# A change to a kernel

A Trainium2 kernel in raw Bass. Each change is traced through the code before it is run; then its result is given, and at the end why.

## The inputs

From the reference program:

~~~python
D_MODEL = 1024
BATCH = 1
SEQ = 256
DEPTH = 1
CHUNK = 64
CONV_DIM = D_MODEL // 2
CONV_WIDTH = 3
ATTN_HEADS = 8
HEAD_DIM = 64
ATTN_DIM = ATTN_HEADS * HEAD_DIM
Q_BLOCK = 128
IN_SPLITS = (CONV_DIM, CONV_DIM, CONV_DIM, ATTN_DIM, ATTN_DIM, ATTN_DIM, ATTN_HEADS, D_MODEL, D_MODEL)
IN_COLS = sum(IN_SPLITS)
N_EXPERTS = 32
TOP_K = 4
D_FF = D_MODEL
SWIGLU_ALPHA = 1.702
SWIGLU_LIMIT = 7.0
ROUTE_BLOCK = 256
RMS_EPS = 1e-5
kernel_name = "hybrid_gated_conv_fox_moe_block"
_drawn_inputs = setup_inputs
def setup_inputs(seed: int = 0) -> dict:
    key = jax.random.key(seed)
    ks = jax.random.split(key, 16)
    f32 = jnp.float32
    nrm = lambda k, shp, s: jax.random.normal(k, shp, f32) * s
    return {
        "x": nrm(ks[0], (BATCH, SEQ, D_MODEL), 1.0),
        "g_mix": 1.0 + nrm(ks[1], (D_MODEL,), 0.02),
        "w_in": nrm(ks[2], (D_MODEL, IN_COLS), D_MODEL ** -0.5),
        "conv_w": nrm(ks[3], (CONV_WIDTH, CONV_DIM), CONV_WIDTH ** -0.5),
        "b_f": 3.0 + nrm(ks[4], (ATTN_HEADS,), 0.5),
        "w_conv_o": nrm(ks[5], (CONV_DIM, D_MODEL), CONV_DIM ** -0.5),
        "w_attn_o": nrm(ks[6], (ATTN_DIM, D_MODEL), ATTN_DIM ** -0.5),
        "w_out": nrm(ks[7], (D_MODEL, D_MODEL), D_MODEL ** -0.5),
        "g_ffn": 1.0 + nrm(ks[8], (D_MODEL,), 0.02),
        "w_router": nrm(ks[9], (D_MODEL, N_EXPERTS), D_MODEL ** -0.5),
        "b_router": nrm(ks[10], (N_EXPERTS,), 0.01),
        "w_gate_up": nrm(ks[11], (N_EXPERTS, D_MODEL, 2 * D_FF), D_MODEL ** -0.5),
        "b_gate_up": nrm(ks[12], (N_EXPERTS, 2 * D_FF), 0.01),
        "w_down": nrm(ks[13], (N_EXPERTS, D_FF, D_MODEL), D_FF ** -0.5),
        "b_down": nrm(ks[14], (N_EXPERTS, D_MODEL), 0.01),
        "g_final": 1.0 + nrm(ks[15], (D_MODEL,), 0.02),
    }
def setup_inputs(seed=0):
    import zlib
    import numpy as np
    out = dict(_drawn_inputs(seed))
    spreads = {}
    factors = {'b_gate_up': 8.0, 'b_down': 8.0, 'g_final': 2.861}
    for name, (base, spread) in spreads.items():
        noise = np.random.default_rng([zlib.crc32(name.encode()), seed]).standard_normal(out[name].shape)
        drawn = base * np.exp(spread * noise) if base else spread * noise
        out[name] = __import__('jax').numpy.asarray(drawn.astype(out[name].dtype))
    for name, factor in factors.items():
        out[name] = (out[name] * factor).astype(out[name].dtype)
    return out
~~~

## The kernel

This version passes the check below. Parts that the changes do not touch are left out, as marked.

~~~python
from contextlib import ExitStack
import concourse.bass as bass
from concourse import mybir
P = 128
D = 1024
SEQ = 256
NT = SEQ // P
KD = D // P
CONV = 512
HEADS = 8
HD = 64
ATT = HEADS * HD
E = 32
TOPK = 4
# ... lines 15 to 17 left out
EPS = 1e-5
NSLOT = 16
SLOT = 2048
CAP = 64
USED = 64
# ... lines 23 to 26 left out
XCOLS = XTASKS + 2
TCOLS = E + XCOLS
# ... lines 29 to 41 left out
AX = mybir.AxisListType
GROUPS = [("q", 0, 1536), ("k", 0, 2048), ("v", 0, 2560), ("cc", 0, 512), ("cx", 0, 1024), ("cb", 0, 0),
# ... lines 44 to 51 left out
NSPLIT = 3
HEAD_0, HEAD_STEP = 24, 3
CUMSUM_AT = 18
def group(kind, half=0):
    return [(k, h) for k, h, _ in GROUPS].index((kind, half))
def last_chunk(g):
    return max(c for c in range(NCHUNK) if CHUNKS[c][0] == g)
def use_of(c):
    g, k = CHUNKS[c]
    kind = GROUPS[g][0]
    return PROJ_USE[kind] + k // 2 if kind in PROJ_USE else 2 * g + k // 4
def chunks_done(u):
# ... lines 64 to 71 stand in the diff
        def sem(name):
            return ctx.enter_context(nc.semaphore(name))
        ps = [ctx.enter_context(nc.psum_tensor(f"ps{i}", [P, 512], F32)) for i in range(8)]
        KB = 1024
        arena = sb("arena", [P, 201 * KB // 4])
        base = nc.sbuf_base - 201 * KB
# ... lines 78 to 83 left out
        def at(name, where, off, shape, dt=F32):
            return nc.alloc_sbuf_tensor_at(name, shape, dt, offset=place[where] + off)
        ring = at("ring", "ring", 0, [P, NSLOT, SLOT])
        x_res = at("x_res", "x", 0, [P, NT, D])
        h_tok = at("h_tok", "h", 0, [P, NT, D])
        w_high = [at("w_high0", "w", 0, [P, 512], F32R)] + \
            [at(f"w_high{i}", "h", 4 * KB * (i - 1), [P, 512], F32R) for i in (1, 2)]
        w_low = [at("w_low0", "w", 2 * KB, [P, 512], F32R)] + \
# ... lines 92 to 98 stand in the diff
        v_tok = at("v_tok", "v", 0, [P, NT, ATT])
        cc = at("cc", "cc", 0, [P, 4, SEQ])
        u_pad = at("u_pad", "u", 0, [P, 4, SEQ + 2])
        zT = [at("zT0", "cc", 0, [P, 4, SEQ], F32R), at("zT1", "u", 0, [P, 4, SEQ], F32R)]
        g_mix_b = at("g_mix_b", "gc", 0, [P, D])
        conv_s = at("conv_s", "gc", 0, [P, 4, SEQ])
        conv_t = at("conv_t", "gc", 4 * KB, [P, 4, SEQ])
        gate_c = at("gate_c", "gc", 0, [P, KD, SEQ])
        gate_a = at("gate_a", "ga", 0, [P, KD, SEQ])
        square0 = at("square0", "ga", 0, [P, 512])
        square1 = at("square1", "u", 0, [P, 512])
        square2 = at("square2", "cc", 0, [P, 512])
        s_sb = [at(f"s_sb{t}", "ga", KB * t, [P, SEQ]) for t in range(NT)]
        p_sb = [at(f"p_sb{t}", "ga", 2 * KB + KB * t, [P, SEQ]) for t in range(NT)]
# ... lines 113 to 118 stand in the diff
        eg4 = at("eg4", "qk", 3 * KB, [P, NT * TOPK, E])
        xsT = [at(f"xsT{i}", "hT", 4 * KB * i, [P, KD, P]) for i in range(2)]
        pick = at("pick", "hT", 8 * KB, [P, NT, P])
        pickg = at("pickg", "hT", 9 * KB, [P, NT, P])
        bsel = [at(f"bsel{i}", "hT", 10 * KB + 512 * i, [P, P]) for i in range(2)]
        table = at("table", "hT", 11 * KB, [P, NT, 2, TCOLS])
        chosen_x = at("chosen_x", "hT", 14 * KB, [P, NT, E])
        act_T = at("act_T", "qk", 0, [P, 512])
        ys = [at(f"ys{h}", "qk", 2 * KB + 2 * KB * h, [P, 512]) for h in range(2)]
# ... lines 128 to 137 left out
        back = [at(f"back{i}", "u", KB * i, [P, SEQ]) for i in range(2)]
# ... lines 139 to 141 left out
        ident = sb("ident", [P, P])
# ... lines 143 to 148 left out
        slot_f = sb("slot_f", [P, CAP]) if USED < CAP else iota_f
# ... lines 150 to 152 left out
        w_fl = sb("w_fl", [P, KD, HEADS])
        fl_high = sb("fl_high", [P, KD, HEADS], F32R)
        fl_low = sb("fl_low", [P, KD, HEADS], F32R)
# ... lines 156 to 161 stand in the diff
        fa = sb("fa", [P, NT, HEADS])
        logf = sb("logf", [P, NT, HEADS])
        c_q = sb("c_q", [P, NT, HEADS])
        neg_c = at("neg_c", "ga", 5 * KB + 512, [HEADS, SEQ])
# ... lines 166 to 168 left out
        top8 = sb("top8", [P, NT, 8])
        idx8 = sb("idx8", [P, NT, 8], U32)
        idxf = sb("idxf", [P, NT, TOPK])
        topn = sb("topn", [P, NT])
        gexp = sb("gexp", [P, NT, TOPK])
        gsum = sb("gsum", [P, NT])
        grec = sb("grec", [P, NT])
        gate4 = sb("gate4", [P, NT, TOPK])
# ... lines 177 to 185 left out
        col_now = sb("col_now", [P, NT, 2, 2])
# ... lines 187 to 198 left out
        bank_read_v = sem("bank_read_v")
        conv_ready = sem("conv_ready")
        pv_done = sem("pv_done")
        gffn_loaded = sem("gffn_loaded")
        chunk_used = sem("chunk_used")
        wrt_loaded = sem("wrt_loaded")
# ... lines 205 to 210 left out
        squares_summed = sem("squares_summed")
        sumsq_ready = sem("sumsq_ready")
        root_ready = sem("root_ready")
        high_ready = sem("high_ready")
        bank_read_s = sem("bank_read_s")
        h_turned = sem("h_turned")
# ... lines 217 to 225 left out
        forget_ln = sem("forget_ln")
        negmax_ready = sem("negmax_ready")
        probs_turned = sem("probs_turned")
# ... lines 229 to 235 stand in the diff
        xsT_ready = sem("xsT_ready")
        back_turned = sem("back_turned")
        back_ready = sem("back_ready")
# ... lines 239 to 243 left out
        ys_ready = sem("ys_ready")
        logits_ready = sem("logits_ready")
# ... lines 246 to 251 left out
        cumsum_ready = sem("cumsum_ready")
        cumsum_read = sem("cumsum_read")
        scores_ready = sem("scores_ready")
# ... lines 255 to 261 stand in the diff
        rank_ready = sem("rank_ready")
        pick_step = sem("pick_step")
        pick_ready = sem("pick_ready")
        chosen_kept = sem("chosen_kept")
        gu_read = sem("gu_read")
# ... lines 267 to 272 left out
        routeT_ready = sem("routeT_ready")
        xbase_ready = sem("xbase_ready")
        xtasks_ready = sem("xtasks_ready")
# ... lines 276 to 282 stand in the diff
        gu_k = w_gate_up.rearrange("e (k p) n -> e p k n", p=P)
        dn_k = w_down.rearrange("e (k p) n -> e p k n", p=P)
# ... lines 285 to 303 left out
        def _(sp):
            for t in range(NT):
                sp.dma_start(x_res[:, t, :], x[0, P * t:P * t + P, :]).then_inc(x_loaded[t], 16)
# ... lines 307 to 310 left out
            def wait_for_slot(it, j, i):
# ... lines 312 to 315 left out
                elif use in (7, TASK_USES - 1):
                    sp.wait_ge(gu_ready if use == 7 else down_ready, it * TPB + (task + 1))
                else:
                    sp.wait_ge(slot_freed, it * (TPB * FREED) + (FREED * task + use + (use < 7)))
            def stream_task(e, it, j):
                for i in range(TASK_USES):
                    u = MIXER_USES + TASK_USES * j + i
                    wait_for_slot(it, j, i)
# ... lines 324 to 340 left out
            for t in range(NT):
                sp.wait_ge(final_ready, t + 1)
                sp.dma_start(out[0, P * t:P * t + P, :], h_tok[:, t, :]).then_inc(out_stored, 16)
            sp.wait_ge(out_stored, 16 * NT)
        @block.gpsimd
        def _(pool):
            n = [0]
            def step(ins):
                n[0] += 1
                ins.then_inc(pool_step, 1)
                pool.wait_ge(pool_step, n[0])
# ... lines 352 to 382 left out
            for m in range(4):
                if m % 2 == 0:
                    pool.wait_ge(bank_read_v, banks_read(group("cx"), m // 2, False))
                step(pool.tensor_scalar(conv_s[:, m, :], u_pad[:, m, 0:SEQ], taps[:, 0, m:m + 1], None, ALU.mult))
                for j in (1, 2):
                    step(pool.tensor_scalar(conv_t[:, m, :], u_pad[:, m, j:j + SEQ], taps[:, j, m:m + 1], None, ALU.mult))
                    step(pool.tensor_tensor(conv_s[:, m, :], conv_s[:, m, :], conv_t[:, m, :], ALU.add))
                pool.nop().then_inc(conv_ready, 1)
            pool.wait_ge(pv_done, HEADS)
            pool.dma_start(g_ffn_b[:, :], g_ffn.rearrange("(a n) -> a n", a=1).broadcast_to([P, D]))\
# ... lines 393 to 405 stand in the diff
                return vector.rearrange("(a n) -> a n", a=1).broadcast_to([P, n])
            act.dma_start(g_mix_b[:, :], spread(g_mix, D)).then_inc(gmix_loaded, 16)
            act.dma_start(w_fl[:, :, :], w_in_k[:, :, FORGET_COL:FORGET_COL + HEADS]).then_inc(small_loaded, 16)
            act.dma_start(bf_b[:, :], spread(b_f, HEADS)).then_inc(small_loaded, 16)
            act.dma_start(taps[:, :, :], conv_w).then_inc(small_loaded, 16)
            act.dma_start(br_b[:, :], spread(b_router, E)).then_inc(small_loaded, 16)
            def load_table(func, i):
                if i == 0:
                    act.wait_ge(warm_made, 1)
                act.activation(warm[:, 1 + i:2 + i], warm[:, 0:1], func)
            def squares(which, t, half, scratch):
                done = 4 * which + (2 * t + half if which != 1 else 2 * half + t)
                if done:
                    act.wait_ge(squares_summed, done)
                act.activation(scratch[:, :], x_res[:, t, 512 * half:512 * half + 512], ACT.Square,
                               accum_out=ss[:, which, t, half:half + 1]).then_inc(squares_summed, 1)
            def root(which, t):
                act.wait_ge(sumsq_ready, NT * which + t + 1)
                act.activation(rstd[:, which, t:t + 1], rstd[:, which, t:t + 1], ACT.Sqrt, scale=1.0 / D)\
                   .then_inc(root_ready, 1)
            def high_part(c):
# ... lines 427 to 429 left out
                if c >= NSPLIT:
                    act.wait_ge(chunk_used, c - NSPLIT + 1)
                act.copy(w_high[c % NSPLIT][:, :], chunk_in_ring(c)).then_inc(high_ready, 1)
            def read_bank(g, b):
                kind, half, _ = GROUPS[g]
                act.wait_ge(chunk_used, last_chunk(g) + 1)
# ... lines 436 to 455 left out
            for i in range(4):
                act.wait_ge(h_turned, i + 1)
                t, kk = i // 2, i % 2
# ... lines 459 to 461 left out
            act.copy(fl_high[:, :, :], w_fl[:, :, :]).then_inc(fl_high_ready, 1)
            load_table(ACT.Ln, 1)
            for c in range(NCHUNK + NSPLIT + 1):
                if c < NCHUNK:
                    high_part(c)
                for g, (kind, half, _) in enumerate(GROUPS):
                    if c != last_chunk(g) + NSPLIT:
                        continue
                    if kind in BY_SCALAR:
                        if kind == "gc" and half == 0:
                            act.wait_ge(zlow_ready, 2)
                            load_table(ACT.Sigmoid, 2)
                        if kind == "gc" and half == 1:
                            act.wait_ge(conv_ready, 4)
                        if kind == "ga" and half == 0:
# ... lines 477 to 482 stand in the diff
                            act.copy(zT[0][:, 2 * b:2 * b + 2, :], conv_s[:, 2 * b:2 * b + 2, :]).then_inc(zhigh_ready, 1)
                    if kind == "ya":
                        for b in range(2):
                            m = 4 * half + 2 * b
                            act.wait_ge(merged_ready, 2 * half + b + 1)
                            act.copy(mT[0][:, m:m + 2, :], gate_c[:, m:m + 2, :]).then_inc(mhigh_ready, 1)
                    if kind == "x":
# ... lines 490 to 495 stand in the diff
                    act.wait_ge(forget_exp1, 1)
                    act.activation(fa[:, :, :], fa[:, :, :], ACT.Ln).then_inc(forget_ln, 1)
                h, off = divmod(c - HEAD_0 - NSPLIT, HEAD_STEP)
# ... lines 499 to 507 left out
                if off == 0 and 0 <= h < HEADS:
# ... lines 509 to 511 left out
                    act.copy(pT_sb[:, :], ps[6][:, 0:3 * P]).then_inc(probsT_ready, 1)
                h, off = divmod(c - HEAD_0 - NSPLIT - 9, HEAD_STEP)
# ... lines 514 to 537 stand in the diff
            def task(n, pair, parity, b):
                act.wait_ge(glu_clamped, n + 1)
                act.activation(sig[:, :], glu[:, :], ACT.Sigmoid, scale=ALPHA).then_inc(sigmoid_ready, 1)
                copy_gathered(pair + 1, 1 - parity, b)
                act.wait_ge(act_turned, n + 1)
                act.copy(act_T[:, :], ps[7][:, :]).then_inc(actT_ready, 1)
                act.wait_ge(down_ready, n + 1)
                act.copy(ys[0][64 * b:64 * b + 64, :], ps[7][0:64, :]).then_inc(ys_ready, 1)
                act.copy(ys[1][64 * b:64 * b + 64, :], ps[7][64:128, :]).then_inc(ys_ready, 1)
                if b == 0:
                    copy_back(pair + 1, 1 - parity)
# ... lines 549 to 557 stand in the diff
                    body(it)
            act.wait_ge(plan_ready, 1)
# ... lines 560 to 570 left out
        def _(dve):
            n = [0]
            def step(ins):
                n[0] += 1
                ins.then_inc(dve_step, 1)
                dve.wait_ge(dve_step, n[0])
            def norm(which, t, gain, done):
                dve.wait_ge(squares_summed, 4 * which + (2 * t + 2 if which != 1 else 4))
                dve.scalar_tensor_tensor(out=rstd[:, which, t:t + 1], in0=ss[:, which, t, 0:1], scalar=EPS * D,
                                         in1=ss[:, which, t, 1:2], op0=ALU.add, op1=ALU.add).then_inc(sumsq_ready, 1)
                dve.wait_ge(root_ready, NT * which + t + 1)
                step(dve.reciprocal(rstd[:, which, t:t + 1], rstd[:, which, t:t + 1]))
                dve.scalar_tensor_tensor(out=h_tok[:, t, :], in0=x_res[:, t, :], scalar=rstd[:, which, t:t + 1],
                                         in1=gain[:, :], op0=ALU.mult, op1=ALU.mult).then_inc(done, 1)
# ... lines 585 to 588 left out
            def read_bank(g, b):
                kind, half, _ = GROUPS[g]
                dve.wait_ge(chunk_used, last_chunk(g) + 1)
# ... lines 592 to 596 left out
                elif kind == "cx":
                    dve.wait_ge(bank_read_s, banks_read(group("cc"), b, True))
                    ins = dve.tensor_tensor(u_pad[:, m:m + 2, 2:2 + SEQ], two, cc[:, m:m + 2, :], ALU.mult)
                elif kind == "cb":
                    dve.wait_ge(conv_ready, m + 2)
                    dve.tensor_tensor(conv_s[:, m:m + 2, :], two, conv_s[:, m:m + 2, :], ALU.mult).then_inc(z_ready, 1)
# ... lines 603 to 608 left out
                elif kind == "yc":
                    dve.wait_ge(bank_read_s, banks_read(group("gc", half), b, True))
                    ins = dve.tensor_tensor(gate_c[:, m:m + 2, :], two, gate_c[:, m:m + 2, :], ALU.mult)
                elif kind == "ya":
                    dve.wait_ge(bank_read_s, banks_read(group("ga", half), b, True))
# ... lines 614 to 617 left out
                ins.then_inc(bank_read_v, 1)
                if kind == "ya":
                    dve.wait_ge(bank_read_v, banks_read(g, b, False))
# ... lines 621 to 629 left out
            for i in range(4):
                dve.wait_ge(hT_high, i + 1)
                t, kk = i // 2, i % 2
                k4 = slice(4 * kk, 4 * kk + 4)
                dve.tensor_tensor(hT[1][:, k4, P * t:P * t + P], ps[4 + i][:, :].rearrange("p (k n) -> p k n", k=4),
                                  hT[0][:, k4, P * t:P * t + P].bitcast(F32), ALU.subtract).then_inc(hT_low, 1)
# ... lines 636 to 638 left out
            for c in range(NCHUNK + NSPLIT + 1):
# ... lines 640 to 645 left out
                if c == last_chunk(0) + NSPLIT:
# ... lines 647 to 653 left out
                    dve.tensor_scalar(fa[:, :, :], fa[:, :, :], 1.0, None, ALU.add).then_inc(forget_exp1, 1)
# ... lines 655 to 657 left out
                if c == CUMSUM_AT + NSPLIT:
                    dve.wait_ge(cumsum_ready, 1)
                    dve.tensor_copy(c_q[:, :, :], ps[7][:, 16:32].rearrange("p (t h) -> p t h", t=NT)).then_inc(cumsum_read, 1)
                    dve.tensor_scalar(neg_c[:, :], ps[7][0:HEADS, 64:64 + SEQ], -1.0, None, ALU.mult).then_inc(cumsum_read, 1)
# ... lines 662 to 675 left out
                if off == 0 and 0 <= h < HEADS:
                    for t in range(NT):
                        u, w = NT * h + t, P * (t + 1)
                        dve.wait_ge(exp_ready, u + 1)
                        step(dve.reciprocal(prec[:, t:t + 1], psum_row[:, t:t + 1]))
                        dve.tensor_scalar(p_sb[t][:, 0:w], p_sb[t][:, 0:w], prec[:, t:t + 1], None, ALU.mult)\
                           .then_inc(probs_ready, 1)
                h, off = divmod(c - HEAD_0 - NSPLIT - 9, HEAD_STEP)
                if off == 0 and 0 <= h < HEADS and h % 2 == 1:
# ... lines 685 to 709 stand in the diff
            step(dve.tensor_tensor(eq4[:, :, :], iota_f[:, 0:E].rearrange("p (a e) -> p a e", a=1).broadcast_to([P, eight, E]),
                                   idxf[:, :, :].rearrange("p t (k a) -> p (t k) a", a=1).broadcast_to([P, eight, E]),
# ... lines 712 to 751 stand in the diff
                dve.tensor_scalar(lin[:, :], ps[5][:, :], LIMIT, -LIMIT, ALU.min, ALU.max).then_inc(gu_read, 1)
                dve.wait_ge(sigmoid_ready, n_task + 1)
                dve.tensor_tensor(swi[:, :], glu[:, :], sig[:, :], ALU.mult).then_inc(swi_ready, 1)
                dve.wait_ge(swi_ready, n_task + 1)
                dve.wait_ge(gu_read, n_task + 2)
                dve.scalar_tensor_tensor(out=act_sb[:, :], in0=lin[:, :], scalar=1.0, in1=swi[:, :], op0=ALU.add, op1=ALU.mult)\
                   .then_inc(act_ready, 1)
            def body(it):
                for q in range(TPB // 2):
# ... lines 761 to 767 stand in the diff
                body(it)
            dve.wait_ge(counts_ready, 1)
            step(dve.tensor_scalar(xneed[:, :], iota_f[0:E, 1:1 + XROUNDS], float(USED), None, ALU.mult))
            step(dve.tensor_scalar(xneed[:, :], xneed[:, :], ps[6][0:E, 128:129], None, ALU.is_lt))
            dve.tensor_reduce(xcount[:, :], xneed[:, :], AX.X, ALU.add).then_inc(xcount_ready, 1)
# ... lines 773 to 782 left out
            dve.scalar_tensor_tensor(out=xst[:, :], in0=xst[:, :], scalar=float(USED), in1=tasks[0:E, E:TCOLS],
                                     op0=ALU.mult, op1=ALU.mult).then_inc(xtasks_ready, 1)
# ... lines 785 to 796 left out
            dve.engine_nop().then_inc(table_ready, 1)
# ... lines 798 to 815 left out
        def _(pe):
            def turn_h(t, ready):
                pe.wait_ge(ready, t + 1)
                for kk in range(2):
                    for k in range(4):
                        c = P * (4 * kk + k)
                        ins = pe.transpose(ps[4 + 2 * t + kk][:, P * k:P * k + P], h_tok[:, t, c:c + P], ident[:, :])
                    ins.then_inc(h_turned, 1)
            def products(c):
                g, k = CHUNKS[c]
                kind = GROUPS[g][0]
                if k == 0 and g >= 2:
                    by_scalar = GROUPS[g - 2][0] in BY_SCALAR
                    pe.wait_ge(bank_read_s if by_scalar else bank_read_v, banks_read(g - 2, 1, by_scalar))
# ... lines 830 to 838 left out
                else:
                    for m in range(4):
                        bank = group_bank(g, m // 2)[:, SEQ * (m % 2):SEQ * (m % 2) + SEQ]
# ... lines 842 to 856 left out
            def turn_probs(h):
# ... lines 858 to 862 left out
                pe.transpose(ps[6][:, 2 * P:3 * P], p_sb[1][:, P:2 * P], ident[:, :]).then_inc(probs_turned, 1)
            def values(h):
# ... lines 865 to 867 left out
                lo = HD * (h % 2)
                pe.matmul(ps[7][lo:lo + HD, 0:SEQ], v_tok[:, 0, HD * h:HD * h + HD], pT_sb[:, 0:SEQ],
# ... lines 870 to 875 stand in the diff
            pe.wait_ge(hT_low, 4)
            for c in range(NCHUNK):
                g, k = CHUNKS[c]
                kind, half, _ = GROUPS[g]
                if kind == "yc" and half == 0 and k % 2 == 0:
                    pe.wait_ge(zlow_ready, k // 2 + 1)
                if kind == "ya" and half == 0:
                    pe.wait_ge(olow_ready, k + 1)
# ... lines 884 to 889 stand in the diff
                        for k in range(KD):
                            high, low = (part[:, k, P * t:P * t + P] for part in hT)
                            for i, (a, w) in enumerate(((high, fl_high), (high, fl_low), (low, fl_high))):
                                ins = pe.matmul(ps[7][:, HEADS * t:HEADS * t + HEADS], a, w[:, k, :],
                                                start=(k == 0 and i == 0), stop=(k == KD - 1 and i == 2))
# ... lines 895 to 906 left out
                if off == 0 and 0 <= h < HEADS:
                    if h == 0:
                        pe.wait_ge(cumsum_read, 2)
                        pe.wait_ge(bank_read_v, banks_read(group("q"), 1, False))
                        pe.wait_ge(bank_read_s, banks_read(group("k"), 1, True))
# ... lines 912 to 916 left out
                if off == 0 and 0 <= h < HEADS:
                    if h == 0:
# ... lines 919 to 946 stand in the diff
            def combine(parity):
# ... lines 948 to 957 stand in the diff
                        u -= 1
                        pe.wait_ge(slot_loaded[u % NSLOT], it * (16 * TPB * TASK_USES // NSLOT) + 16 * (u // NSLOT + 1))
                        lhsT, rows = xsT[parity][:, k - 1, stationary], ring[:, u % NSLOT, :]
                    for g in range(4):
                        bank, lo = ps[4 + g // 2], 64 * (g % 2)
                        ins = pe.matmul(bank[lo:lo + 64, :], lhsT, rows[:, 512 * g:512 * g + 512],
                                        start=(k == 0), stop=(k == KD))
                    if k > 0:
                        ins.then_inc(slot_freed if k < KD else gu_ready, 1)
            def down(it, j):
                for k in range(KD):
                    u = MIXER_USES + TASK_USES * j + 8 + k // 2
                    if k % 2 == 0:
                        pe.wait_ge(slot_loaded[u % NSLOT], it * (16 * TPB * TASK_USES // NSLOT) + 16 * (u // NSLOT + 1))
                    lo = P * (k % 4) + 64 * (k // 4)
                    w = in_slot(u, 2)[:, k % 2, :]
                    for half in range(2):
                        ins = pe.matmul(ps[7][64 * half:64 * half + 64, :], act_T[:, lo:lo + 64],
                                        w[:, 512 * half:512 * half + 512], start=(k == 0), stop=(k == KD - 1))
                    if k % 2 == 1:
                        ins.then_inc(slot_freed if k < KD - 1 else down_ready, 1)
            def body(it):
# ... lines 980 to 989 stand in the diff
                    pe.wait_ge(ys_ready, task * 2 + 2)
                    if b == 0:
                        combine(1 - q)
                    pe.wait_ge(act_ready, task + 1)
                    for c in range(4):
                        ins = pe.transpose(ps[7][:, P * c:P * c + P], act_sb[:, P * c:P * c + P], ident[:, :])
                    ins.then_inc(act_turned, 1)
                    pe.wait_ge(actT_ready, task + 1)
# ... lines 998 to 1015 stand in the diff
                body(it)
            pe.wait_ge(xsT_ready, BODIES // 2 * TPB + 2)
            pe.wait_ge(ys_ready, BODIES // 2 * TPB * 2 + 2)
# ... lines 1019 to 1044 left out
            with pe.Fori(BODIES // 2, BODIES) as it:
                body(it)
            pe.wait_ge(plan_ready, 1)
            bodies = pe.value_load(plan_i[0:1, XCOLS:XCOLS + 1], min_val=0, max_val=XBODIES)
            with pe.If(bodies > 0):
                with pe.Fori(0, bodies) as xt:
                    body(xt + BODIES)
# ... lines 1052 to 1059 stand in the diff
    from concourse.bass_utils import run_bass_kernel_spmd as _run
# ... lines 1061 to 1067 stand in the diff
        arrays[f"in_{name}"] = a
        args.append(nc.dram_tensor(f"in_{name}", a.shape, mybir.dt.from_np(a.dtype), kind="ExternalInput").ap())
    args.append(nc.dram_tensor("out_0", (1, SEQ, D), F32, kind="ExternalOutput").ap())
    build(nc, *args)
    r = _run(nc, [arrays], core_ids=[0])
    return r.results[0]["out_0"]
~~~

## The check

Each version is built for the chip and then run in the instruction-level simulator with its race detector on. The run must end, and the outputs must be finite and agree with the reference within bounds. A version can fail by a data race, a semaphore race, a deadlock, NaN or inf, wrong values, a read of memory that it has not written, or a refusal by the build. The simulator fills memory that was never written with NaN and refuses most reads of bytes that still belong to an earlier tile.

## Change 1, to the kernel above

~~~diff
--- before.py
+++ after.py
@@ -64,8 +64,8 @@
     return max(c for c in range(NCHUNK) if use_of(c) == u) + 1
 def banks_read(g, b, by_scalar):
     return 2 * sum((k in BY_SCALAR) == by_scalar for k, _, _ in GROUPS[:g]) + b + 1
-def build(nc, x, g_mix, w_in, conv_w, b_f, w_conv_o, w_attn_o, w_out, g_ffn, w_router, b_router,
-          w_gate_up, b_gate_up, w_down, b_down, g_final, out):
+def build(nc, x, g_mix, w_in, conv_w, b_f, w_conv_o, w_attn_o, w_out, g_ffn, g_ffn_cols, w_router,
+          b_router, w_gate_up, b_gate_up, w_down, b_down, g_final, out):
     with ExitStack() as ctx:
         def sb(name, shape, dt=F32):
             return ctx.enter_context(nc.sbuf_tensor(name, shape, dt))
@@ -92,7 +92,6 @@
             [at(f"w_low{i}", "h", 4 * KB * (i - 1) + 2 * KB, [P, 512], F32R) for i in (1, 2)]
         hT = [at(f"hT{i}", "hT", 8 * KB * i, [P, KD, SEQ], F32R) for i in range(2)]
         mT = [at(f"mT{i}", "hT", 8 * KB * i, [P, KD, SEQ], F32R) for i in range(2)]
-        h2T = at("h2T", "hT", 0, [P, KD, SEQ])
         qT = at("qT", "qk", 0, [P, 4, SEQ])
         kT = at("kT", "qk", 4 * KB, [P, 4, SEQ])
         oT = [at(f"oT{i}", "qk", 4 * KB * i, [P, 4, SEQ], F32R) for i in range(2)]
@@ -113,6 +112,7 @@
         pT_sb = at("pT_sb", "ga", 4 * KB, [P, 3 * P])
         g_ffn_b = at("g_ffn_b", "v", 0, [P, D])
         w_rt = at("w_rt", "u", 3 * KB, [P, KD, E])
+        x2T = [at("x2T0", "qk", 4 * KB, [P, 4, SEQ]), at("x2T1", "cc", 0, [P, 4, SEQ])]
         logits = at("logits", "qk", 0, [P, NT, E])
         chosen = at("chosen", "qk", KB, [P, NT, E])
         eq4 = at("eq4", "qk", 2 * KB, [P, NT * TOPK, E])
@@ -156,6 +156,7 @@
         taps = sb("taps", [P, 3, 4])
         bf_b = sb("bf_b", [P, HEADS])
         br_b = sb("br_b", [P, E])
+        g_ffn_col = sb("g_ffn_col", [P, KD])
         ss = sb("ss", [P, 3, NT, 2])
         rstd = sb("rstd", [P, 3, NT])
         fz = sb("fz", [P, NT, HEADS])
@@ -229,7 +230,11 @@
         exp_ready = sem("exp_ready")
         probsT_ready = sem("probsT_ready")
         ohigh_ready = sem("ohigh_ready")
-        h2T_by_scalar = sem("h2T_by_scalar")
+        x2_turned = sem("x2_turned")
+        x2T_by_scalar = sem("x2T_by_scalar")
+        rstd_ready = sem("rstd_ready")
+        h2_scaled = sem("h2_scaled")
+        h2_by_pool = sem("h2_by_pool")
         top_ready = sem("top_ready")
         gexp_ready = sem("gexp_ready")
         gathered = sem("gathered")
@@ -255,7 +260,7 @@
         scores_read = sem("scores_read")
         probs_ready = sem("probs_ready")
         olow_ready = sem("olow_ready")
-        h2T_by_vector = sem("h2T_by_vector")
+        x2T_by_vector = sem("x2T_by_vector")
         cleared = sem("cleared")
         index_ready = sem("index_ready")
         chosen_ready = sem("chosen_ready")
@@ -276,7 +281,9 @@
         plan_turned = sem("plan_turned")
         table_ready = sem("table_ready")
         combined = sem("combined")
-        h2_ready = sem("h2_ready")
+        h2_by_vector = sem("h2_by_vector")
+        sel_ready = sem("sel_ready")
+        router_ready = sem("router_ready")
         w_in_k = w_in.rearrange("(k p) n -> p k n", p=P)
         proj = {"yc": w_conv_o.rearrange("(k p) n -> p k n", p=P), "ya": w_attn_o.rearrange("(k p) n -> p k n", p=P),
                 "x": w_out.rearrange("(k p) n -> p k n", p=P)}
@@ -393,13 +400,25 @@
                 .then_inc(gffn_loaded, 16)
             pool.wait_ge(chunk_used, last_chunk(group("yc", 1)) + 1)
             pool.dma_start(w_rt[:, :, :], w_router.rearrange("(k p) n -> p k n", p=P)).then_inc(wrt_loaded, 16)
+            pool.dma_start(g_ffn_col[:, :], g_ffn_cols).then_inc(wrt_loaded, 16)
             pool.wait_ge(merged_ready, 4)
             step(pool.memset(bias_gu[:, :], 0.0))
             pool.dma_start(bias_gu[0:E, :], b_gate_up).then_inc(bgu_loaded, 16)
+            pool.wait_ge(wrt_loaded, 16 * 2)
+            pool.tensor_tensor(w_rt[:, :, :], w_rt[:, :, :], g_ffn_col[:, :].rearrange("p (k a) -> p k a", a=1)
+                               .broadcast_to([P, KD, E]), ALU.mult).then_inc(router_ready, 1)
             pool.wait_ge(mlow_ready, 4)
             pool.dma_start(bias_down[:, :], b_down).then_inc(bdown_loaded, 16)
             pool.dma_start(g_final_b[:, :], g_final.rearrange("(a n) -> a n", a=1).broadcast_to([P, D]))\
                 .then_inc(gfinal_loaded, 16)
+            pool.wait_ge(squares_summed, 2 * NT * 2)
+            pool.memset(back[1][:, :], 0.0).then_inc(cleared, 1)
+            for b in range(2):
+                pool.memset(bsel[b][:, :], 0.0).then_inc(cleared, 1)
+            pool.memset(table[:, :, :, E:TCOLS], 0.0).then_inc(cleared, 1)
+            pool.wait_ge(gffn_loaded, 16)
+            pool.wait_ge(h2_scaled, 1)
+            pool.tensor_tensor(h_tok[:, NT - 1, :], h_tok[:, NT - 1, :], g_ffn_b[:, :], ALU.mult).then_inc(h2_by_pool, 1)
         @block.scalar
         def _(act):
             def spread(vector, n):
@@ -477,6 +496,8 @@
                             act.wait_ge(pv_done, HEADS)
                         for b in range(2):
                             read_bank(g, b)
+                        if kind == "ga" and half == 1:
+                            load_table(ACT.Sqrt, 3)
                     if kind == "cb":
                         for b in range(2):
                             act.wait_ge(z_ready, b + 1)
@@ -490,6 +511,11 @@
                         for t in range(NT):
                             act.wait_ge(bank_read_v, banks_read(g, t, False))
                             squares(1, t, half, square1)
+                if c == last_chunk(group("x", 0)) + 4 + NSPLIT:
+                    for t in range(NT):
+                        act.wait_ge(x2_turned, t + 1)
+                        act.copy(x2T[0][:, :, P * t:P * t + P], ps[4 + t][:, :].rearrange("p (k n) -> p k n", k=4))\
+                           .then_inc(x2T_by_scalar, 1)
                 if c == last_chunk(0) + NSPLIT:
                     act.wait_ge(forget_abs, 1)
                     act.activation(fa[:, :, :], fa[:, :, :], ACT.Exp, scale=-1.0).then_inc(forget_exp, 1)
@@ -514,24 +540,21 @@
                 if off == 0 and 0 <= h < HEADS and h % 2 == 1:
                     act.wait_ge(pv_done, h + 1)
                     act.copy(oT[0][:, h // 2, :], ps[7][:, 0:SEQ]).then_inc(ohigh_ready, 1)
-            load_table(ACT.Sqrt, 3)
             for t in range(NT):
                 root(1, t)
+            act.wait_ge(rstd_ready, 1)
+            act.activation(h_tok[:, NT - 1, :], x_res[:, NT - 1, :], ACT.Copy, scale=rstd[:, 1, NT - 1:NT])\
+               .then_inc(h2_scaled, 1)
             load_table(ACT.Exp, 4)
-            for i in (0, 2):
-                act.wait_ge(h_turned, 4 + i + 1)
-                t, kk = i // 2, i % 2
-                act.copy(h2T[:, 4 * kk:4 * kk + 4, P * t:P * t + P],
-                         ps[4 + i][:, :].rearrange("p (k n) -> p k n", k=4)).then_inc(h2T_by_scalar, 1)
-            for t in range(NT):
-                act.wait_ge(top_ready, t + 1)
+            for t in range(NT):
+                act.wait_ge(top_ready, 1)
                 act.activation(gexp[:, t, :], top8[:, t, 0:TOPK], ACT.Exp, bias=topn[:, t:t + 1],
                                accum_out=gsum[:, t:t + 1]).then_inc(gexp_ready, 1)
             load_table(ACT.Sigmoid, 5)
-            def copy_gathered(pair, parity, half):
+            def copy_gathered(pair, parity, half, bank=ps[6]):
                 act.wait_ge(gathered, pair * 2 + half + 1)
                 act.copy(xsT[parity][:, 4 * half:4 * half + 4, :],
-                         ps[6][:, :].rearrange("p (k n) -> p k n", k=4)).then_inc(xsT_ready, 1)
+                         bank[:, :].rearrange("p (k n) -> p k n", k=4)).then_inc(xsT_ready, 1)
             def copy_back(pair, parity):
                 act.wait_ge(back_turned, pair + 1)
                 act.copy(back[parity][:, :], ps[6][:, 0:SEQ]).then_inc(back_ready, 1)
@@ -549,9 +572,8 @@
             def body(it):
                 for j in range(TPB):
                     task(it * TPB + j, it * (TPB // 2) + j // 2, j // 2, j % 2)
-            act.wait_ge(logits_ready, 1)
             for half in range(2):
-                copy_gathered(0, 0, half)
+                copy_gathered(0, 0, half, ps[6 + half])
             copy_back(0, 0)
             for half_of_bodies in range(2):
                 with act.Fori(BODIES // 2 * half_of_bodies, BODIES // 2 * (half_of_bodies + 1)) as it:
@@ -685,25 +707,27 @@
                     dve.wait_ge(ohigh_ready, h // 2 + 1)
                     dve.tensor_tensor(oT[1][:, h // 2, :], ps[7][:, 0:SEQ], oT[0][:, h // 2, :].bitcast(F32),
                                       ALU.subtract).then_inc(olow_ready, 1)
-            dve.wait_ge(gffn_loaded, 16)
-            for t in range(NT):
-                norm(1, t, g_ffn_b, h2_ready)
-            for i in (1, 3):
-                dve.wait_ge(h_turned, 4 + i + 1)
-                t, kk = i // 2, i % 2
-                dve.tensor_copy(h2T[:, 4 * kk:4 * kk + 4, P * t:P * t + P],
-                                ps[4 + i][:, :].rearrange("p (k n) -> p k n", k=4)).then_inc(h2T_by_vector, 1)
-            dve.memset(back[1][:, :], 0.0).then_inc(cleared, 1)
-            for b in range(2):
-                dve.memset(bsel[b][:, :], 0.0).then_inc(cleared, 1)
-            dve.memset(table[:, :, :, E:TCOLS], 0.0).then_inc(cleared, 1)
-            dve.wait_ge(logits_ready, 1)
-            step(dve.tensor_tensor(logits[:, :, :], ps[7][:, 0:NT * E].rearrange("p (t e) -> p t e", t=NT),
-                                   br_b[:, :].rearrange("p (a e) -> p a e", a=1).broadcast_to([P, NT, E]), ALU.add))
-            for t in range(NT):
-                step(dve.max(top8[:, t, :], logits[:, t, :]))
-                dve.tensor_scalar(topn[:, t:t + 1], top8[:, t, 0:1], -1.0, None, ALU.mult).then_inc(top_ready, 1)
+            for t in range(NT):
+                dve.wait_ge(x2_turned, NT + t + 1)
+                dve.tensor_copy(x2T[1][:, :, P * t:P * t + P], ps[4 + t][:, :].rearrange("p (k n) -> p k n", k=4))\
+                   .then_inc(x2T_by_vector, 1)
+            dve.wait_ge(squares_summed, 2 * NT * 2)
+            for t in range(NT):
+                dve.scalar_tensor_tensor(out=rstd[:, 1, t:t + 1], in0=ss[:, 1, t, 0:1], scalar=EPS * D,
+                                         in1=ss[:, 1, t, 1:2], op0=ALU.add, op1=ALU.add).then_inc(sumsq_ready, 1)
+            dve.wait_ge(root_ready, 2 * NT)
+            dve.reciprocal(rstd[:, 1, :], rstd[:, 1, :]).then_inc(rstd_ready, 1)
+            dve.wait_ge(rstd_ready, 1)
+            for t in range(NT):
+                dve.wait_ge(logits_ready, t + 1)
+                ins = dve.scalar_tensor_tensor(out=logits[:, t, :], in0=ps[7][:, E * t:E * t + E], scalar=rstd[:, 1, t:t + 1],
+                                               in1=br_b[:, :], op0=ALU.mult, op1=ALU.add)
+            step(ins)
+            dve.max(top8[:, 0, :], logits[:, 0, :])
+            step(dve.max(top8[:, 1, :], logits[:, 1, :]))
+            for t in range(NT):
                 dve.max_index(idx8[:, t, :], top8[:, t, :], logits[:, t, :]).then_inc(index_ready, 1)
+            dve.tensor_scalar(topn[:, :], top8[:, :, 0], -1.0, None, ALU.mult).then_inc(top_ready, 1)
             dve.wait_ge(index_ready, NT)
             step(dve.tensor_copy(idxf[:, :, :], idx8[:, :, 0:TOPK]))
             eight = NT * TOPK
@@ -712,40 +736,48 @@
                                    ALU.is_equal))
             dve.tensor_reduce(chosen[:, :, :], eq4[:, :, :].rearrange("p (t k) e -> p t e k", t=NT), AX.X, ALU.add)\
                .then_inc(chosen_ready, 1)
-            dve.wait_ge(gexp_ready, NT)
-            step(dve.reciprocal(grec[:, :], gsum[:, :]))
-            for t in range(NT):
-                step(dve.tensor_scalar(gate4[:, t, :], gexp[:, t, :], grec[:, t:t + 1], None, ALU.mult))
-            step(dve.tensor_tensor(eg4[:, :, :], eq4[:, :, :], gate4[:, :, :].rearrange("p t (k a) -> p (t k) a", a=1)
-                                   .broadcast_to([P, eight, E]), ALU.mult))
-            step(dve.tensor_reduce(table[:, :, 1, 0:E], eg4[:, :, :].rearrange("p (t k) e -> p t e k", t=NT), AX.X, ALU.add))
+            dve.wait_ge(gffn_loaded, 16)
+            for t in range(NT - 1):
+                dve.scalar_tensor_tensor(out=h_tok[:, t, :], in0=x_res[:, t, :], scalar=rstd[:, 1, t:t + 1],
+                                         in1=g_ffn_b[:, :], op0=ALU.mult, op1=ALU.mult).then_inc(h2_by_vector, 1)
             dve.wait_ge(rank_ready, 1)
             step(dve.scalar_tensor_tensor(out=table[:, :, 0, 0:E], in0=ps[6][:, 0:NT * E].rearrange("p (t e) -> p t e", t=NT),
                                           scalar=1.0, in1=chosen[:, :, :], op0=ALU.add, op1=ALU.mult))
             step(dve.tensor_scalar(table[:, :, 0, 0:E], table[:, :, 0, 0:E], -1.0, None, ALU.add))
-            dve.wait_ge(cleared, 4)
-            def make_pick(pair, parity):
-                def own(ins, i):
-                    ins.then_inc(pick_step, 1)
-                    dve.wait_ge(pick_step, pair * (1 + 2 * NT) + i)
-                own(dve.tensor_copy(col_now[:, :, :, :], table[:, :, :, bass.ds(pair * 2, 2)]), 1)
-                slots = slot_f[:, :].rearrange("p (a s) -> p a s", a=1).broadcast_to([P, 2, CAP])
+            slots = slot_f[:, :].rearrange("p (a s) -> p a s", a=1).broadcast_to([P, 2, CAP])
+            def columns(pair, c, i):
+                dve.tensor_copy(col_now[:, :, c, :], table[:, :, c, bass.ds(pair * 2, 2)]).then_inc(pick_step, 1)
+                dve.wait_ge(pick_step, pair * 2 + i)
+                return [col_now[:, t, c, :].rearrange("p (b a) -> p b a", a=1).broadcast_to([P, 2, CAP]) for t in range(NT)]
+            def make_pick(pair):
+                for t, rank_b in enumerate(columns(pair, 0, 1)):
+                    ins = dve.tensor_tensor(pick[:, t, :].rearrange("p (b s) -> p b s", b=2), slots, rank_b, ALU.is_equal)
+                ins.then_inc(pick_ready, 1)
+            def make_back(pair, parity):
+                gates = columns(pair, 1, 2)
+                dve.wait_ge(pick_ready, pair + 1)
                 for t in range(NT):
-                    rank_b, gate_b = (col_now[:, t, c, :].rearrange("p (b a) -> p b a", a=1).broadcast_to([P, 2, CAP])
-                                      for c in range(2))
-                    own(dve.tensor_tensor(pick[:, t, :].rearrange("p (b s) -> p b s", b=2), slots, rank_b,
-                                          ALU.is_equal), 2 + 2 * t)
-                    own(dve.tensor_tensor(pickg[:, t, :].rearrange("p (b s) -> p b s", b=2),
-                                          pick[:, t, :].rearrange("p (b s) -> p b s", b=2), gate_b, ALU.mult), 3 + 2 * t)
+                    dve.tensor_tensor(pickg[:, t, :].rearrange("p (b s) -> p b s", b=2),
+                                      pick[:, t, :].rearrange("p (b s) -> p b s", b=2), gates[t], ALU.mult)
                 dve.tensor_copy(bsel[parity][0:E, :].rearrange("p (b s) -> p b s", b=2),
                                 tasks[0:E, bass.ds(pair * 2, 2)].rearrange("p (b a) -> p b a", a=1)
-                                .broadcast_to([E, 2, CAP])).then_inc(pick_ready, 1)
-            make_pick(0, 0)
+                                .broadcast_to([E, 2, CAP])).then_inc(sel_ready, 1)
+            make_pick(0)
+            dve.wait_ge(gexp_ready, NT)
+            step(dve.reciprocal(grec[:, :], gsum[:, :]))
+            for t in range(NT):
+                ins = dve.tensor_scalar(gate4[:, t, :], gexp[:, t, :], grec[:, t:t + 1], None, ALU.mult)
+            step(ins)
+            step(dve.tensor_tensor(eg4[:, :, :], eq4[:, :, :], gate4[:, :, :].rearrange("p t (k a) -> p (t k) a", a=1)
+                                   .broadcast_to([P, eight, E]), ALU.mult))
+            step(dve.tensor_reduce(table[:, :, 1, 0:E], eg4[:, :, :].rearrange("p (t k) e -> p t e k", t=NT), AX.X, ALU.add))
+            dve.wait_ge(cleared, 4)
+            make_back(0, 0)
             dve.tensor_copy(chosen_x[:, :, :], chosen[:, :, :]).then_inc(chosen_kept, 1)
             dve.wait_ge(chosen_kept, 1)
+            dve.engine_nop().then_inc(gu_read, 1)
             for b in range(2):
                 dve.memset(ys[b][:, :], 0.0).then_inc(ys_ready, 1)
-            dve.engine_nop().then_inc(gu_read, 1)
             def task(n_task):
                 dve.wait_ge(gu_ready, n_task + 1)
                 dve.tensor_scalar(glu[:, :], ps[4][:, :], LIMIT, None, ALU.min).then_inc(glu_clamped, 1)
@@ -761,7 +793,8 @@
                     pair = it * (TPB // 2) + q
                     dve.wait_ge(gathered, pair * 2 + 2)
                     dve.wait_ge(back_turned, pair + 1)
-                    make_pick(pair + 1, 1 - q)
+                    make_pick(pair + 1)
+                    make_back(pair + 1, 1 - q)
                     for b in range(2):
                         task(it * TPB + 2 * q + b)
             with dve.Fori(0, BODIES // 2) as it:
@@ -870,6 +903,17 @@
                           start=True, stop=False, skip_group_check=True)
                 pe.matmul(ps[7][lo:lo + HD, P:SEQ], v_tok[:, 1, HD * h:HD * h + HD], pT_sb[:, SEQ:3 * P],
                           start=False, stop=True, skip_group_check=True).then_inc(pv_done, 1)
+            def turn_x2(t, half):
+                pe.wait_ge(bank_read_v, banks_read(group("x", half), t, False))
+                for k in range(4):
+                    c = P * (4 * half + k)
+                    ins = pe.transpose(ps[4 + t][:, P * k:P * k + P], x_res[:, t, c:c + P], ident[:, :])
+                ins.then_inc(x2_turned, 1)
+            def logits_part(t, half):
+                for k in range(4):
+                    ins = pe.matmul(ps[7][:, E * t:E * t + E], x2T[half][:, k, P * t:P * t + P], w_rt[:, 4 * half + k, :],
+                                    start=(half == 0 and t == 0 and k == 0), stop=False, skip_group_check=True)
+                return ins
             pe.wait_ge(consts_made, 1)
             for t in range(NT):
                 turn_h(t, h_ready)
@@ -884,6 +928,14 @@
                 if kind == "x" and half == 0 and k % 2 == 0:
                     pe.wait_ge(mlow_ready, k // 2 + 1)
                 products(c)
+                if c == last_chunk(group("x", 0)) + 4:
+                    for t in range(NT):
+                        turn_x2(t, 0)
+                if c == last_chunk(group("x", 0)) + 7:
+                    pe.wait_ge(x2T_by_scalar, NT)
+                    pe.wait_ge(router_ready, 1)
+                    for t in range(NT):
+                        logits_part(t, 0)
                 if c == last_chunk(0):
                     pe.wait_ge(fl_low_ready, 1)
                     for t in range(NT):
@@ -919,28 +971,24 @@
                         pe.wait_ge(bank_read_s, banks_read(group("v"), 1, True))
                     values(h)
             for t in range(NT):
-                turn_h(t, h2_ready)
-            pe.wait_ge(h2T_by_scalar, 2)
-            pe.wait_ge(h2T_by_vector, 2)
-            pe.wait_ge(wrt_loaded, 16)
-            for t in range(NT):
-                for k in range(KD):
-                    ins = pe.matmul(ps[7][:, E * t:E * t + E], h2T[:, k, P * t:P * t + P], w_rt[:, k, :],
-                                    start=(k == 0), stop=(k == KD - 1))
-            ins.then_inc(logits_ready, 1)
+                turn_x2(t, 1)
+            for t in range(NT):
+                pe.wait_ge(x2T_by_vector, t + 1)
+                logits_part(t, 1).then_inc(logits_ready, 1)
             pe.wait_ge(chosen_ready, 1)
             pe.matmul(ps[6][:, 0:E], below[:, :], chosen[:, 0, :], start=True, stop=True)
             pe.matmul(ps[6][:, E:2 * E], ones[:, :], chosen[:, 0, :], start=True, stop=False)
             pe.matmul(ps[6][:, E:2 * E], below[:, :], chosen[:, 1, :], start=False, stop=True).then_inc(rank_ready, 1)
-            def gather(pair, half):
+            def gather(pair, half, bank=ps[6]):
                 pe.wait_ge(pick_ready, pair + 1)
                 for k in range(4):
                     c = P * (4 * half + k)
                     for t in range(NT):
-                        ins = pe.matmul(ps[6][:, P * k:P * k + P], h_tok[:, t, c:c + P], pick[:, t, :],
+                        ins = pe.matmul(bank[:, P * k:P * k + P], h_tok[:, t, c:c + P], pick[:, t, :],
                                         start=(t == 0), stop=(t == NT - 1))
                 ins.then_inc(gathered, 1)
-            def turn_back():
+            def turn_back(pair):
+                pe.wait_ge(sel_ready, pair + 1)
                 for t in range(NT):
                     ins = pe.transpose(ps[6][:, P * t:P * t + P], pickg[:, t, :], ident[:, :])
                 ins.then_inc(back_turned, 1)
@@ -948,10 +996,12 @@
                 return [[pe.matmul(ps[2 * t + half][:, :], back[parity][:, P * t:P * t + P], ys[half][:, :],
                                    start=False, stop=False, skip_group_check=True) for half in range(2)]
                         for t in range(NT)]
-            def gate_up(it, j, b, parity):
+            def gate_up(it, j, b, parity, pair):
                 stationary = slice(CAP * b, CAP * b + CAP)
                 for k in range(KD + 1):
                     u = MIXER_USES + TASK_USES * j + k
+                    if b == 0 and k in (1, 5):
+                        pe.wait_ge(xsT_ready, pair * 2 + (k + 3) // 4)
                     if k == 0:
                         lhsT, rows = bsel[parity][:, stationary], bias_gu
                     else:
@@ -980,10 +1030,8 @@
                 for j in range(TPB):
                     q, b = j // 2, j % 2
                     task, pair = it * TPB + j, it * (TPB // 2) + q
-                    if b == 0:
-                        pe.wait_ge(xsT_ready, pair * 2 + 2)
                     pe.wait_ge(gu_read, task + 1)
-                    gate_up(it, j, b, q)
+                    gate_up(it, j, b, q, pair)
                     if b == 1:
                         pe.wait_ge(back_ready, pair + 2)
                     gather(pair + 1, b)
@@ -998,18 +1046,18 @@
                     down(it, j)
                     if b == 0:
                         pe.wait_ge(xsT_ready, pair * 2 + 3)
-                        turn_back()
+                        turn_back(pair + 1)
             pe.wait_ge(cleared, 4)
-            for half in range(2):
-                if half:
-                    pe.wait_ge(xsT_ready, 1)
-                gather(0, half)
-            pe.wait_ge(ys_ready, 2)
-            zero16 = ys[0][:, :].bitcast(BF16)
+            pe.wait_ge(bank_read_v, banks_read(len(GROUPS) - 1, 1, False))
+            zero16 = back[1][:, :].bitcast(BF16)
             for i in range(4):
                 pe.matmul(ps[i][:, :], zero16[:, 0:P], zero16[:, 0:512], start=True, stop=False, skip_group_check=True)
-            pe.wait_ge(xsT_ready, 2)
-            turn_back()
+            pe.wait_ge(h2_by_vector, 1)
+            pe.wait_ge(h2_by_pool, 1)
+            for half in range(2):
+                gather(0, half, ps[6 + half])
+            pe.wait_ge(xsT_ready, 1)
+            turn_back(0)
             pe.wait_ge(back_ready, 1)
             pe.wait_ge(bgu_loaded, 16)
             with pe.Fori(0, BODIES // 2) as it:
@@ -1052,8 +1100,8 @@
             pe.wait_ge(ys_ready, bodies * (2 * TPB) + (2 * E + 2))
             for ins in combine(1):
                 ins[-1].then_inc(combined, 1)
-_INS = ["x", "g_mix", "w_in", "conv_w", "b_f", "w_conv_o", "w_attn_o", "w_out", "g_ffn", "w_router", "b_router",
-        "w_gate_up", "b_gate_up", "w_down", "b_down", "g_final"]
+_INS = ["x", "g_mix", "w_in", "conv_w", "b_f", "w_conv_o", "w_attn_o", "w_out", "g_ffn", "g_ffn_cols", "w_router",
+        "b_router", "w_gate_up", "b_gate_up", "w_down", "b_down", "g_final"]
 def kernel(**inputs):
     import numpy as _np
     import concourse.bacc as _bacc
@@ -1061,7 +1109,9 @@
     nc = _bacc.Bacc("TRN2", target_bir_lowering=False, num_devices=1)
     arrays, args = {}, []
     for name in _INS:
-        a = _np.asarray(inputs[name])
+        a = _np.asarray(inputs["g_ffn" if name == "g_ffn_cols" else name])
+        if name == "g_ffn_cols":
+            a = a.reshape(KD, P).T
         if name == "conv_w":
             a = a.reshape(3, CONV // P, P).transpose(2, 0, 1)
         a = _np.ascontiguousarray(a)
~~~

### Trace

1. The diff, in order.
- Signature, `_INS` and host code: new input `g_ffn_cols`, made as `reshape(KD, P).T`.
- Buffers: `h2T` goes. `x2T` arrives at qk 4 KiB and cc 0, and `g_ffn_col` adds 32 bytes.
- Semaphores: x2_turned, x2T_by_scalar, x2T_by_vector, rstd_ready, h2_scaled, h2_by_pool, h2_by_vector, sel_ready, router_ready.
- Pool: scales `w_rt`, does the four clears, multiplies h_tok tile 1 by the gain.
- Scalar: earlier Sqrt table, copies of x2T[0], scaled copy of h_tok tile 1, first gathers from ps[6] and ps[7].
- Vector: x2T[1], rstd, logits from ps[7], pick and back split in two.
- PE: raw x2 transposed into ps[4] and ps[5], logits in two halves in ps[7], zeroing from `back[1]`, `xsT_ready` waits moved inside `gate_up`.

2. Host layout. Column k, row p of `g_ffn_cols` is g[128k+p], and `w_rt` is loaded with "(k p) n -> p k n", so the rows match. The two DMAs give 32 and Pool waits `16 * 2`, the full count, before the in-place multiply. All operands are SBUF, legal for GpSimd. The 32-byte growth is small, and the space total cannot be formed from the printed lines.

3. Mathematics. rstd·(x·(g·w)) + b equals the old logit up to fp32 rounding. The logits instruction has one PSUM input, with scalar and in1 in SBUF, which is legal.

4. Does x2T overwrite live data? x2T[0] (qk 4 to 8 KiB) lies over kT and oT[1]. Its copy follows x2_turned, issued after chunk last(x0)+4, and those products depend on the ya products. x2T[1] lies over zT[0], finished at yc. `ys[1]` (qk 4 to 6 KiB) is cleared only after DVE has passed logits_ready 2. Closed.

5. Is the mixer tail free of deadlock? Let L = last_chunk(x0); x has 8 chunks per half, so PE acts at L+4 and L+7, and L+8 is the last chunk. At L+4 PE waits for the x0 bank reads, done by DVE at its iteration L+3, before it prepares chunk L+4. Scalar copies at L+7 after `high_part(L+7)`, which needs chunk_used L+5, already given. PE at L+7 waits x2T_by_scalar 2 after its products, and router_ready needs only merged_ready 4 and loads. No cycle.

6. ps[4] and ps[5]. PE passed x2T_by_scalar 2 before `turn_x2(t, 1)` refills them. DVE waits `NT + t + 1` = 3, 4, matching increments three and four. Each t has its own bank, so no collision there.

7. Written-bits in ps[7]. Only half 0, t 0, k 0 has start=True, which clears the whole bank's bits. The t=1 columns then overwrite at their first matmul and accumulate afterwards; no second start intervenes. Per the Trainium skill's PSUM page, this is the valid idiom for groups in disjoint columns. The older contents of ps[7] were read before olow_ready, which ya waits for.

8. Can DVE read ps[7] while PE writes it? PE does `logits_part(t, 1).then_inc(logits_ready, 1)` per t, and DVE waits `logits_ready, t + 1`. With the semaphore at 1, DVE may read columns 0:32 while PE writes 32:64 of the same bank, and no semaphore forbids it. The bytes are disjoint. The Trainium skill's PSUM page says such a pair collides on the bank if simultaneous. In time, DVE releases t=1 through x2T_by_vector 2 first. It then issues two rstd sums, waits root_ready 4 (two Sqrt activations on Scalar), takes a reciprocal and waits for it. PE needs only four 32-column matmuls after that release. Overlap is improbable, but this stays an open ordering weakness, decided by whether the detector asks for order per bank or overlap.

9. rstd chain. sumsq_ready reaches 3 and 4 as `root(1, t)` expects, and root_ready reaches 4 = `2 * NT`. The reciprocal is followed by a wait on rstd_ready, so its use as pointer scalar is fresh. Sqrt is loaded after the last gate read, and the Square and Copy operations between do not need another anchor.

10. h_tok. Scalar writes tile 1 (h 4 to 8 KiB), DVE tile 0, over w_high and w_low parts. Both follow squares_summed 8, which implies that all x banks were read and so all chunks used. Pool multiplies tile 1 after h2_scaled 1 and gffn_loaded. PE waits h2_by_vector 1 (NT-1 = 1) and h2_by_pool 1 before gathering.

11. Clears on Pool. squares_summed 8 ends both square1 use (u 0 to 2 KiB) and mT use (hT), so back[1], bsel and table are free. The table columns E:TCOLS are disjoint from DVE's 0:E. PE and DVE wait cleared 4. zero16 is 256 fp32 words seen as 512 bf16, enough for `[:, 0:512]`. Banks 0 to 3 were read before, by the last bank_read_v wait.

12. DVE steps that wait only on the second of two writes: logits, top8, gate4 and pick; the two pickg writes are covered by the later bsel copy's sel_ready. The skill calls the VectorE queue strict FIFO, with a flush between operations. The body also has the ps[4] read released to PE by the later gu_read of `lin`. A completed later instruction on that engine stands for the earlier one. Closed, with slight reserve over how the detector models it.

13. Pick counts. Pair 0 waits pick_step 1 and 2, pair 1 waits 3 and 4, pair p waits 2p+1 and 2p+2, with two increments per pair. Column 1 of table is read only after its reduce is stepped and after cleared 4. Refilling pick and pickg waits gathered 2·pair+2 and back_turned pair+1.

14. gate_up. For k=0 it reads `bsel[parity]` before any xsT wait. Is it written? turn_back(0) waits sel_ready 1 before the loop, and turn_back(pair+1) waits sel_ready pair+2 in the pair before. At k=1 the wait is 2·pair+1 and at k=5 it is 2·pair+2, before halves 0 and 1 are read. At b=0 the next gather into ps[6] comes after k=5, so the copies of the last gather are done; before the first pair PE also waits back_ready 1, and at b=1 it waits back_ready pair+2.

15. First gather. Half 0 goes to ps[6] and half 1 to ps[7]; rank and logits were consumed before pick_ready 1. turn_back(0) waits xsT_ready 1, so ps[6] was copied. ps[7] is next written by the act transposes, after k=5 demanded xsT_ready 2. Scalar's order, copy, copy, copy_back, matches. xsT[0] lies over mT[0], dead by then.

16. gexp waits top_ready 1, given by one instruction that writes both topn columns; top8 was stepped. gu_read's nop keeps the count at one, and the ys clears still give ys_ready 2. chosen is kept in chosen_x before act_T can overwrite it.

17. Weighing. Values, counts and lifetimes close. The riskiest new access is the DVE read of ps[7] at logits_ready 1 beside PE's t=1 matmuls. Its bytes are disjoint, and the root and reciprocal chain puts it well after them in time, though no semaphore does. The forecast is a pass, with a bank conflict as the main alternative.

Verdict before the run: it passes the check (chance of passing: 62 in 100).

### Result

The version failed with a data race.

~~~text
PsumBankConflict: PSUM bank conflict (core 0): DVE READ(ps7) and the earlier PE WRITE(ps7) both use PSUM bank 7, partitions 0-31, and nothing orders them: the earlier instruction is PE instruction #1374 and engine DVE is only synchronized with PE instructions through #1370.
Prior Instruction I-4500 :  PE Matmult out=[dt.float32@ps7_set+32:[[512, 128], [1, 32]]] in=[dt.float32@w_rt_85_set+224:[[256, 128], [1, 32]], dt.float32@x2T1_87_set+896:[[1024, 128], [1, 128]]] start_tensor_calc=False stop_tensor_calc=False tile_size=(128, 128) tile_position=(0, 0)  update:S[logits_ready]++1
Current Instruction I-2429 : DVE TensorScalarPtr wait:S[logits_ready]>=1 out=[dt.float32@logits_88_set:[[64, 128], [1, 32]]] in=[dt.float32@ps7_set:[[512, 128], [1, 32]], dt.float32@rstd_set+2:[[6, 128], [1, 1]], dt.float32@br_b_set:[[32, 128], [1, 32]]] op0=AluOpType.mult reverse0=False op1=AluOpType.add reverse1=False apply_transpose=False is_tensor_scalar_addr=False is_scalar_tensor_tensor=True is_tensor_tensor_scan=False negate_second_output=False 
~~~

## Trying a fix

Step 8 of the trace found this. The DVE read is the t=0 logits instruction, released by `logits_ready` at 1; PE's write at ps7 column 32 is a t=1 matmul of half 1, numbered 1374. DVE is synchronized only through 1370, yet both use bank 7.

~~~diff
--- before.py
+++ after.py
@@ -720,5 +720,5 @@
             dve.wait_ge(rstd_ready, 1)
             for t in range(NT):
-                dve.wait_ge(logits_ready, t + 1)
+                dve.wait_ge(logits_ready, NT)
                 ins = dve.scalar_tensor_tensor(out=logits[:, t, :], in0=ps[7][:, E * t:E * t + E], scalar=rstd[:, 1, t:t + 1],
                                                in1=br_b[:, :], op0=ALU.mult, op1=ALU.add)
~~~

Waiting for `NT` puts both DVE reads of ps7 after the last logits matmul. The two increments come from PE alone, which needs only `x2T_by_vector` at 2, given earlier by DVE, so no cycle arises. Later ps7 use follows `pick_ready`. The split first gather uses separate banks and the x2 copies do too. What remains is a later fault hidden by this stop, chiefly in the reordered pick, clear and `gate_up` waits. Chance of passing: 77 in 100.

The patched version passed the check.

The pass confirms that waiting for both `logits_ready` increments supplies the missing order; the patched version was not run on a chip. The patch cures the fault: a semaphore now puts the last t=1 matmul before either DVE read. It gives up the early read of the t=0 logits, which was never safe while PE still had t=1 matmuls to run in the same bank.

## Why change 1 failed

The rule that decides is the detector's: two engines that use one PSUM bank on the same partitions need an order between them, even at disjoint columns, and the accesses need not overlap in time. Before the change, PE gave one increment after the matmuls of both t, and DVE waited for it before reading `ps[7]`.

On a chip, the PSUM page says simultaneous accesses raise `PSUM_COLLISION` and give colliding readers mostly wrong data, disjoint columns included. Here DVE frees the t=1 matmuls by x2T_by_vector and then waits through two Sqrt activations and a reciprocal. Overlap is unlikely but not excluded; not run on a chip.

The trace in hindsight. Step 8 found the exact pair and wrote that "no semaphore forbids it", then let a time estimate keep the finding open: "Overlap is improbable". Step 17 ranked it below a pass. Step 8 asked whether the detector wants order per bank or actual overlap, but left that question unanswered. The stated check names a race detector, and the PSUM page's rule is to guard by bank × quadrant with semaphores, not by address. The root and reciprocal chain orders DVE after Scalar; it says nothing about PE's t=1 matmuls.

The code showed it before the run: wait 1 is met by the t=0 increment, and no other DVE wait before the first read names an increment that PE issues after the t=1 matmuls.

Step 12's remaining reserve, about steps that wait only on the second of two DVE writes, concerns lines that the patched version keeps, and the simulator accepted them there. That settles nothing about the chip.

To carry over. When a change splits one completion signal into one per column range of a PSUM bank, check that each write by the other engine to that bank and quadrant is ordered before or after each read; disjoint columns and a long delay are not an order.
